# A change to a kernel

A Trainium2 kernel in raw Bass. Each change is traced through the code before it is run; then its result is given, and at the end why.

## The inputs

From the reference program:

~~~python
D_MODEL = 1024
BATCH = 1
SEQ = 256
DEPTH = 2
GRID_W = 64
CTX_LEN = 256
MIX_WIDTH = D_MODEL
N_BRANCH = 3
EPS = 1e-6
ROPE_THETA = 10000.0
SSD_HEAD_DIM = 64
SSD_HEADS = MIX_WIDTH // SSD_HEAD_DIM
SSD_GROUPS = 4
SSD_HPG = SSD_HEADS // SSD_GROUPS
SSD_STATE = 128
SSD_CONV = 5
SSD_CHUNK = 128
SSD_CONV_DIM = MIX_WIDTH + 2 * SSD_GROUPS * SSD_STATE
SSD_PROJ = MIX_WIDTH + SSD_CONV_DIM + 2 * SSD_HEADS
RWKV_HEAD_DIM = 64
RWKV_HEADS = MIX_WIDTH // RWKV_HEAD_DIM
RWKV_DECAY_LORA = 64
RWKV_AAA_LORA = 64
RWKV_GATE_LORA = 128
RWKV_GN_EPS = 64e-5
RWKV_PROJ = 3 * MIX_WIDTH + RWKV_DECAY_LORA + RWKV_AAA_LORA + RWKV_GATE_LORA
RWKV_SPLITS = [MIX_WIDTH, 2 * MIX_WIDTH, 3 * MIX_WIDTH, 3 * MIX_WIDTH + RWKV_DECAY_LORA, 3 * MIX_WIDTH + RWKV_DECAY_LORA + RWKV_AAA_LORA]
NA_HEAD_DIM = 64
NA_HEADS = MIX_WIDTH // NA_HEAD_DIM
NA_ROWS = 8
NA_COLS = 16
NA_QBLK = 16
NA_PROJ = 3 * MIX_WIDTH
GATE_PROJ = N_BRANCH * D_MODEL
MOE_GROUPS = 4
MOE_EXPERTS_PER_GROUP = 4
~~~

The reference program's inputs, by name, type and shape:

~~~text
x: float32 [1, 256, 1024]
c: float32 [1, 1024]
ctx: float32 [1, 256, 1024]
c_ctx: float32 [1024]
w_mod: float32 [2, 1024, 6144]
b_mod: float32 [2, 6144]
norm1_w: float32 [2, 1024]
norm2_w: float32 [2, 1024]
w_in: float32 [2, 1024, 12576]
ssd_conv_w: float32 [2, 5, 2048]
ssd_conv_b: float32 [2, 2048]
ssd_dt_bias: float32 [2, 2, 16]
ssd_a_log: float32 [2, 2, 16]
ssd_d: float32 [2, 16]
ssd_norm_w: float32 [2, 1024]
rwkv_mu: float32 [2, 3328]
rwkv_w0: float32 [2, 2, 1024]
rwkv_w2: float32 [2, 2, 64, 1024]
rwkv_a0: float32 [2, 2, 1024]
rwkv_a2: float32 [2, 2, 64, 1024]
rwkv_g2: float32 [2, 128, 1024]
rwkv_k_k: float32 [2, 1024]
rwkv_k_a: float32 [2, 1024]
rwkv_r_k: float32 [2, 16, 64]
rwkv_ln_w: float32 [2, 1024]
rwkv_ln_b: float32 [2, 1024]
na_rpb: float32 [2, 16, 15, 31]
w_branch: float32 [2, 3, 1024, 1024]
w_out: float32 [2, 1024, 1024]
moe_w_group: float32 [2, 1024, 4]
moe_b_group: float32 [2, 4]
moe_w_expert: float32 [2, 1024, 16]
moe_b_expert: float32 [2, 16]
moe_w_gate: float32 [2, 16, 1024, 768]
moe_w_up: float32 [2, 16, 1024, 768]
moe_w_down: float32 [2, 16, 768, 1024]
final_norm_w: float32 [1024]
~~~

## The kernel

This version passes the check below. Parts that the changes do not touch are left out, as marked.

~~~python
from collections import namedtuple
from contextlib import ExitStack, contextmanager
import numpy as np
import concourse.bass as bass
from concourse import mybir
F32 = mybir.dt.float32
ALU = mybir.AluOpType
ACT = mybir.ActivationFunctionType
AX = mybir.AxisListType
P = 128
D = 1024
KT = D // P
LC = 256
TT = 512
NT = TT // P
# ... lines 16 to 51 left out
def constants():
# ... lines 53 to 68 left out
    tok = np.arange(256)
# ... lines 70 to 77 left out
    before = (j[:, None] < j[None]).astype(np.float32)
    bd = {n: (j[:, None] // n == j[None] // n).astype(np.float32) for n in (16, 32, 64)}
    eye64 = np.eye(64, dtype=np.float32)
# ... lines 81 to 85 left out
    put("eye64", np.tile(eye64, (2, 1)))
# ... lines 87 to 93 left out
    first = np.clip(col - 8, 0, 48)
# ... lines 95 to 101 left out
class Steps:
    def __init__(self, eng, sem, turn=0, per=0, before=0):
        self.eng, self.sem, self.base, self.per, self.n = eng, sem, turn * per if per else 0, per, before
        self.before = before
    def put(self, ins):
        ins.then_inc(self.sem, 1)
        self.n += 1
    def settle(self):
        self.eng.wait_ge(self.sem, self.base + self.n)
    def do(self, ins):
        self.put(ins)
        self.settle()
    def end(self):
        assert self.n - self.before == self.per, f"a turn takes {self.n - self.before} steps, not {self.per}"
# ... lines 116 to 133 left out
def const(k, name):
    at, n = CONSTS[name]
    return k.const[:, at:at + n]
# ... lines 137 to 174 left out
        for dst, src in slab_parts(k, k.plans[0], h):
# ... lines 176 to 196 left out
def modulation(k):
    nc, l = k.nc, k.layer
    with ExitStack() as st:
# ... lines 200 to 203 left out
        ring = st.enter_context(nc.sbuf_tensor(f"mod_ring{l}", [P, 4, 4, 1024], F32))
# ... lines 205 to 210 left out
        sq = st.enter_context(nc.sbuf_tensor(f"sq_first{l}", [P, 2, TT], F32))
        rinv = st.enter_context(nc.sbuf_tensor(f"rinv_first{l}", [P, TT], F32))
        sums = k.bank[5]
        k.ssq = st.enter_context(nc.sbuf_tensor(f"ssq_first{l}", [P, TT], F32))
# ... lines 215 to 395 left out
def norm_first(k, flag):
    nc, l = k.nc, k.layer
    with ExitStack() as st:
        s = st.enter_context(phase(nc, DENSE + " updated moved square summed root normed affine"))
        sq = st.enter_context(nc.sbuf_tensor(f"sq_first{l}", [P, 3, TT], F32))
        rinv = st.enter_context(nc.sbuf_tensor(f"rinv_first{l}", [P, TT], F32))
# ... lines 402 to 442 left out
class ModAhead:
    RING = 4
    def __init__(self, k, layer, blocks, ring, sums, turned, part, silu, selector):
        self.k, self.layer, self.first, self.n, self.ring, self.silu, self.selector = k, layer, blocks[0], len(blocks), ring, silu, selector
# ... lines 447 to 454 left out
    def add(self, v, do, i, loaded, free):
# ... lines 456 to 458 left out
        for c in range(2):
            by = self.silu[:, kt, c:c + 1]
# ... lines 461 to 470 left out
    def sums(self, bank):
        nc = self.k.nc
        for j in range(4):
            parts = self.part.rearrange("p c b (m j) -> p j (c b m)", j=4)[:, j]
# ... lines 475 to 482 left out
        for which, (name, first) in enumerate((("norm1", 8), ("norm2", 32))):
# ... lines 484 to 487 left out
def residual_out(k, t0):
    nc, l = k.nc, k.layer
    with ExitStack() as st:
        s = st.enter_context(phase(nc, STREAM + " updated square summed"))
        sq = st.enter_context(nc.sbuf_tensor(f"sq_out{l}", [P, 2, TT], F32))
        block = st.enter_context(nc.Block())
        banks = [b[:, t0:] for b in k.bank[0:4]]
# ... lines 495 to 525 left out
def ssd_mix(k, xbc, wdt, par, y, t0):
# ... lines 527 to 532 left out
    with ExitStack() as st:
# ... lines 534 to 541 left out
        H, tmp, yo = sb("H", 2, 2, 3, 256), sb("offs", 2, 4, 64), sb("yo", 2, 256)
        rot, cosu = (H[:, 1, d, 0:2] for d in range(2))
        flat = W[:].rearrange("p a d h c -> p (a d h c)")
        raw = flat[:, 0:4 * (LC + 4)].rearrange("p (a s c) -> p a s c", a=2, s=2)
# ... lines 546 to 554 left out
        A, OFF, S, Y, CB = k.bank[0:2], k.bank[2], (k.bank[6], k.bank[3]), k.bank[4:6], k.bank[7]
# ... lines 556 to 810 left out
        def _(v):
            tt, stt = nc.vector.tensor_tensor, nc.vector.scalar_tensor_tensor
# ... lines 813 to 849 left out
            def scaled(u):
# ... lines 851 to 855 left out
                if len(both) == 2:
                    if u:
                        v.wait_ge(s.added, u)
                    tt(tmp[:], off, grow, ALU.mult).then_inc(s.scaled, 1)
# ... lines 860 to 891 left out
            def taps(n):
                v.wait_ge(s.padded, n + 1)
                out = cv[:, n % 2]
                for i in range(5):
                    w, src = col(k, "conv_w", 16 * i + of[n]), raw[:, n % 2, :, i:i + LC]
# ... lines 897 to 900 left out
            def sines(j):
# ... lines 902 to 904 left out
                tt(rot[:, j % 2], k.bank[4 + j % 2][:, 0:LC], const(k, "sin"), ALU.mult).then_inc(s.sines, 1)
# ... lines 906 to 944 left out
def bias_rows(k, bias, f):
    for h in range(2):
        for q in range(2):
            for rr in range(2):
                r = 2 * q + rr
                src = k.d.na_bias[k.layer, 2 * f + h, 3 - r:7 - r].rearrange("i c k -> c i k")
                yield bias[64 * rr:64 * rr + 64, f % 2, 2 * h + q, LC:].rearrange("p (r c) -> p r c", r=4), src
def branch_streams(k, t0):
# ... lines 953 to 958 left out
    with ExitStack() as st:
# ... lines 960 to 966 left out
        zs, sq, ssq, rinv = sb("zs", 2, TT), sb("sq_gate", 2, TT), sb("ssq_gate", TT), sb("rinv_branch", TT)
# ... lines 968 to 975 left out
        raw = qk[:].rearrange("p a c -> p (a c)")[:, 0:4 * (LC + 2)].rearrange("p (j a c) -> p j a c", j=2, a=2)
# ... lines 977 to 980 left out
        first = (t0, 0)
        sums = k.bank[4][:, 0:n]
        S, T, Y = k.bank[0:4], k.bank[4:6], k.bank[6:8]
# ... lines 984 to 989 left out
        def _(sp):
            def ask(place, at):
                sp.dma_start(k.ring[:, place], w[:, :, at:at + 512]).then_inc(loaded[place], 16)
# ... lines 993 to 996 left out
            def ask_bias(f):
                for to, src in bias_rows(k, bias, f):
                    sp.dma_start(to, src).then_inc((s.bias0, s.bias1)[f % 2], 16)
# ... lines 1000 to 1055 left out
        def _(pe):
# ... lines 1057 to 1069 left out
            def queries_and_keys():
                for j in range(16):
# ... lines 1072 to 1076 left out
                    if j == 1:
                        pe.wait_ge(s.summed, KT - 1)
                        nc.tensor.matmul(sums, const(k, "ones"), ssq[:, t0:], start=True, stop=True).then_inc(s.sum, 1)
            def values():
                for j in range(8):
# ... lines 1082 to 1084 left out
                    pe.wait_ge(*((s.qk_out, j + 13) if j < 4 else (s.root, 1)))
# ... lines 1086 to 1126 left out
            def turn_y(u):
                if u:
                    pe.wait_ge(s.ysaved, 2 * u)
                    nc.tensor.transpose(Y[u % 2][:, P:2 * P], ysb[:, (u - 1) % 2], const(k, "ident")).then_inc(s.ready, 1)
# ... lines 1131 to 1174 left out
        def _(act):
            ac = nc.scalar.activation
            def square(j):
                act.wait_ge(s.multiplied, j + 1)
                if j >= 3:
                    act.wait_ge(s.summed, j - 2)
                ac(sq[:, j % 2, t0:] if j else ssq[:, t0:], y[:, j, t0:], ACT.Square).then_inc(s.square, 1)
# ... lines 1182 to 1190 left out
            def queries_and_keys():
                for j in range(16):
                    act.wait_ge(s.qk_done, j + 1)
                    ac(qk[:, j, first[j // 8]:], k.bank[j % 4][:, first[j // 8]:], ACT.Copy).then_inc(s.qk_out, 1)
# ... lines 1195 to 1197 left out
            def values():
                for j in range(8):
                    act.wait_ge(s.v_done, j + 1)
                    ac(vtok[:, j % 4, 512 * (j // 4):512 * (j // 4) + 512], k.bank[j], ACT.Copy).then_inc(s.v_out, 1)
# ... lines 1202 to 1211 left out
            def turned(j):
# ... lines 1213 to 1216 left out
                ac(pt[:, j % 3].rearrange("p t c -> p (t c)")[:, 0:keys(q)], T[j % 2][:, 0:keys(q)], ACT.Copy).then_inc(s.turned_out, 1)
            def low_inputs():
                act.wait_ge(s.low_vec, 1)
                for j in range(2):
                    act.wait_ge(s.low_done, j + 1)
                    ac(raw[:, j, :, 1:1 + LC], three(T[j], 2), ACT.Copy).then_inc(s.low_raw, 1)
# ... lines 1223 to 1246 left out
        def _(v):
            tt = nc.vector.tensor_tensor
            mod = Steps(v, s.mod_vec)
            def add_square(j):
                v.wait_ge(s.square, j + 1)
                if j >= 2:
                    v.wait_ge(s.summed, j - 1)
                tt(ssq[:, t0:], ssq[:, t0:], sq[:, j % 2, t0:], ALU.add).then_inc(s.summed, 1)
            def gate_and_norm():
# ... lines 1256 to 1263 left out
                v.wait_ge(s.root, 2)
# ... lines 1265 to 1336 left out
            do = Steps(v, s.low_vec)
            v.wait_ge(s.scores, 2 * NU)
            do.do(nc.vector.memset(raw, 0.0))
            for t in range(KT - 1):
                second_merge(t)
            for j in range(2):
                v.wait_ge(s.low_done, 2)
                v.wait_ge(s.low_raw, j + 1)
                token_shift(nc, do, raw[:, j], three(low[:, j], 2), col(k, ("mu_wa", "mu_g")[j]))
            second_merge(KT - 1)
def rwkv_parts(k):
    place = [k.ring[:, h].rearrange("p kt c -> p (kt c)") for h in range(2)]
# ... lines 1349 to 1360 stand in the diff
def token_shift(nc, do, raw, out, mu):
    mid = raw[:, :, 1:1 + LC]
    do.do(nc.vector.tensor_tensor(out, raw[:, :, 0:LC], raw[:, :, 2:2 + LC], ALU.add))
# ... lines 1364 to 1384 left out
def stage_counts():
    made, a, v, evacuations, out = [0, 0], 0, 0, [], []
    for stage in STAGES:
# ... lines 1388 to 1392 left out
                a += how == "copy"
                v += how != "copy"
        evacuations.append(takes)
# ... lines 1396 to 1402 stand in the diff
def rwkv_heads(k, y, t0):
    nc, l = k.nc, k.layer
    n = TT - t0
    TURNS = KT
    NC = 8
    LOOPED = TURNS - 2
    first_out = t0 // 64
    out_chunks = range(first_out, NC)
    segs = slice(t0 // LC, 2)
    with ExitStack() as st:
# ... lines 1413 to 1419 stand in the diff
        parts = rwkv_parts(k)
        w3, lora, g2, raw, ld, kk, tmp, low = parts.w3, parts.lora, parts.g2, parts.raw, parts.ld, parts.kk, parts.tmp, parts.low
        rkv, cc, bb, ks = sb("rkv", 3, TT), sb("cc", 2, 2, TT), sb("bb", 2, 2, TT), sb("ks", TT)
        bv, yb = sb("bv", TT), sb("yb", TT)
        pall, pc, ln = sb("pall", KT, N_RCOL + 7), sb("pc", N_RCOL + 7), sb("ln", 2)
        half, em, gg, fixed = sb("half", 2, NC), sb("em", 2, NC), sb("gg", 2, NC), sb("fixed", 2)
        gm = sb("gm", 2, 4, NC, 64)
        second_w3 = gm[:].rearrange("p h j c t -> p (h j c t)")[:, 0:3 * D].rearrange("p (j kt c) -> p j kt c", j=3, kt=KT)
        inv = [sb(f"inv{h}", 7, NC, 64) for h in range(2)]
        bkt, ag, vt = sb("bkt", 2, 2, NC, 64), sb("ag", 2, NC, 2, 64), sb("vt", 2, NC, 64)
        rp = sb("rp", 2, NC, 64)
        sg = bkt[:, 0].rearrange("p j c t -> p j (c t)")
        ce, ci, aa = cc[:, 0], cc[:, 1], bb[:, 0]
        r, kf, vv = (rkv[:, j] for j in range(3))
        block = st.enter_context(nc.Block())
        win = k.d.w_in[l].rearrange("(kt p) c -> p kt c", p=P)
        one = lambda ap: ap.rearrange("p (o c) -> p o c", o=1)
# ... lines 1437 to 1449 stand in the diff
        def mask(name, swapped):
            return const(k, name)[:, 64 * swapped:64 * swapped + 64]
        def slot(h, name):
            return inv[h][:, SLOT[name]]
        yq = slot(0, "o").rearrange("p c t -> p (c t)")
        wu = [inv[h][:, 0:2].rearrange("p a c t -> p (a c t)").rearrange("p (c t) -> p c t", c=NC) for h in range(2)]
# ... lines 1456 to 1458 left out
        chunk = lambda c: slice(64 * c, 64 * c + 64)
# ... lines 1460 to 1462 left out
        def _(sp):
            def projection_weights(turn, j, into, done):
                sp.dma_start(into[:, j], win[:, :, C_R + D * j + P * turn:C_R + D * j + P * turn + P]).then_inc(done, 16)
            def lora_weights(turn):
                at = slice(P * turn, P * turn + P)
                sp.dma_start(lora, k.d.wa2[l, :, :, at]).then_inc(s.low_in, 16)
                sp.dma_start(g2, k.d.g2[l, :, at]).then_inc(s.low_in, 16)
# ... lines 1470 to 1488 left out
        def _(pe):
            mm = nc.tensor.matmul
            def cell(bank, to, at, w, left, right, start=True, done=None):
                m = mm(k.bank[bank][H[to], at:at + w], left, right, start=start, stop=True, skip_group_check=True)
                if done is not None:
                    m.then_inc(done, 1)
            def hold(sem, count):
                pe.wait_ge(sem, count)
                pe.sem_inc(s.passed, 1)
            def projection_step(j, kt, w=w3, banks=RAW_BANK):
                m = mm(k.bank[banks[j]][:, WHOLE[j]:], w[:, j, kt], k.h[:, kt, WHOLE[j]:], start=kt == 0, stop=kt == KT - 1)
# ... lines 1500 to 1504 left out
            def decay_and_rate(z, banks):
                mm(k.bank[banks[0]], lora[0:64, z], low[0:64, 0], start=True, stop=True).then_inc(s.wa, 1)
                mm(k.bank[banks[1]], lora[64:128, z], low[64:128, 0], start=True, stop=True).then_inc(s.wa, 1)
            def gate_and_norm(c):
                pe.wait_ge(s.wa_in, c(4, 4))
                mm(k.bank[GATE_BANK][:, 0:n], g2[:], low[:, 1, t0:], start=True, stop=True).then_inc(s.gate, 1)
                pe.wait_ge(s.gate, c(1, 1))
# ... lines 1512 to 1532 stand in the diff
                for c in chunks:
                    for h, z in PAIRS:
                        if c == chunks[0] and z == 0:
                            hold(*free[j, h])
                        cell(GRAM_BANKS[j][h], z ^ h, 64 * c, 64, bb[H[h], j // 2, z, chunk(c)], cc[H[h], j % 2, z, chunk(c)], True,
                             s.gdone if c == NC - 1 else None)
            def gram_turned(b):
                hold(s.tok, b(8, 8))
                for c in range(NC):
                    for h, z in PAIRS:
                        cell(TURNED_BANKS[h], z ^ h, 64 * c, 64, ce[H[h], z, chunk(c)], bb[H[h], 0, z, chunk(c)], True, s.gdone if c == NC - 1 else None)
            def gram_other(b):
                for c in range(NC):
                    for z in range(2):
                        cell(OTHER_BANK, z, 64 * c, 64, bb[H[1], 0, z, chunk(c)], ce[H[1], z, chunk(c)], True, s.gdone if c == NC - 1 else None)
            def bonus(b, ended):
                hold(s.bonus_in, b(1, 1))
                if ended:
                    hold(s.vlog, ended(1, 1))
                mm(k.bank[BONUS_BANK], const(k, "headones"), ks[:], start=True, stop=True).then_inc(s.bonus_d, 1)
# ... lines 1553 to 1630 left out
            def step(b, pos):
                for z in range(2):
                    if pos > 1:
                        hold((s.st0, s.st1)[z], b(6, pos - 1))
                    for h in range(2):
                        cell(CHAIN_BANKS[z], h, 0, 64, mt[z][H[h], ORDER64[z][pos]], state(z, pos)[H[h]], True, (s.ch0, s.ch1)[z])
            def crossing(b, c, kept, filler):
# ... lines 1638 to 1645 left out
                if b:
                    step(b, 3)
                    hold(s.rin, b(2, 2))
# ... lines 1649 to 1652 left out
                    key_turns(c, 1)
                if b:
                    step(b, 4)
# ... lines 1656 to 1669 stand in the diff
                        across(z, 6)
                if c:
                    gram_block(c, 0, range(NC))
                if b:
                    for z in range(2):
                        hold((s.st0, s.st1)[z], b(6, 6))
                        across(z, 7, s.y_done if z else None)
                if c:
                    gram_turned(c)
# ... lines 1679 to 1695 stand in the diff
            def mix(b, c, raws, project):
                at = [0]
                def filler(count):
# ... lines 1699 to 1755 left out
            def proj(t):
                h, j = t // 2 % 2, t % 2
                if t >= 2:
                    pe.wait_ge(s.merged, t - 1)
                for kt in range(KT):
                    m = mm(projs[j][:, 0:n], merge_slab(k, h)[:, 1, kt, P * j:P * j + P], y[:, kt, t0:], start=kt == 0, stop=kt == KT - 1)
# ... lines 1762 to 1772 stand in the diff
                        gate(t + 2)
            first = turn_value(0)
            pe.sem_inc(s.y_done, 2)
# ... lines 1776 to 1798 left out
        def _(act):
            ac = nc.scalar.activation
            def keep(j, c, nth, banks=RAW_BANK):
                act.wait_ge(s.proj, nth)
                act.wait_ge(s.shifted, c(3, (3, 1, 2)[j]))
                ac(raw[:, j, segs if j == 0 else slice(0, 2), 1:1 + LC],
                   k.bank[banks[j]][:, WHOLE[j]:].rearrange("p (a c) -> p a c", c=LC), ACT.Copy).then_inc(s.rawin, 1)
            def keep_middle(c):
                act.wait_ge(s.pcd, c(1, 1))
                for j in (1, 2, 0):
                    ac(three(rkv[:, j], 2), raw[:, j, :, 1:1 + LC], ACT.Identity, scale=p1(KEEP + j)).then_inc(s.mid, 1)
            def decay_and_rate(z, c, banks):
                act.wait_ge(s.wa, c(4, 2 * z + 2))
                ac(ld[:, z], k.bank[banks[0]], ACT.Sigmoid, bias=p1(W0 + z)).then_inc(s.wa_in, 1)
                ac(aa[:, z], k.bank[banks[1]], ACT.Sigmoid, bias=p1(A0 + z)).then_inc(s.wa_in, 1)
            def key_square(c):
                act.wait_ge(s.kfd, c(1, 1))
                ac(tmp, kf, ACT.Square, scale=p1(KK)).then_inc(s.kksq, 1)
            def gate(c, at):
                act.wait_ge(s.gate, c(1, 1))
                ac(y[:, at, t0:], one(k.bank[GATE_BANK][:, 0:n]), ACT.Copy).then_inc(s.gate_in, 1)
# ... lines 1820 to 1823 left out
            def inverse_norm(c):
                act.wait_ge(s.normin, c(1, 1))
                ac(tmp, tmp, ACT.Ln).then_inc(s.less, 1)
                act.wait_ge(s.less, c(1, 1))
                ac(tmp, tmp, ACT.Exp, scale=-0.5, bias=fixed[:, 0:1]).then_inc(s.invn, 1)
            def decay_powers(c):
                act.wait_ge(s.cen, c(1, 1))
                act.wait_ge(s.inner, c(2, 2))
                ac(ld, ci, ACT.Exp, scale=DECAY_SCALE).then_inc(s.grown, 1)
# ... lines 1833 to 1835 left out
            def tokens(b):
                for j in range(2):
                    act.wait_ge(s.tmade, b(16, 4 * j + 4))
                    for h in range(2):
# ... lines 1840 to 1849 stand in the diff
            def gram(b, j, done, chunks):
                act.wait_ge(s.gdone, b(22, done))
                for h in range(2):
                    ac(gm[:, h, j, chunks], eight(k.bank[GRAM_BANKS[j][h]])[:, chunks], ACT.Copy).then_inc(s.gevac, 1)
            def inverse(b, g):
                for h, nth, into, how, bank in EVACUATIONS[g]:
                    if how == "copy":
                        act.wait_ge((s.prod0, s.prod1)[h], b(2 * N_PROD, 2 * nth))
                        ac(slot(h, into), eight(k.bank[bank]), ACT.Copy).then_inc(s.ev_a, 1)
            def gram_times_v(b):
                act.wait_ge(s.g1, b(4, 4))
                for h in range(2):
                    ac(ag[:, h, :, 1], eight(k.bank[GTV_BANKS[h]]), ACT.Copy).then_inc(s.g1in, 1)
            def apply_inverse(b):
                act.wait_ge(s.p2, b(8, 4))
                for h in range(2):
# ... lines 1866 to 1876 stand in the diff
                act.wait_ge(s.vlog, b(1, 1))
                ac(yq[:, t0:], yq[:, t0:], ACT.Exp, scale=-0.5).then_inc(s.root, 1)
            whole, outs = slice(0, NC), slice(first_out, NC)
            def mix(b, c, at, project):
                inverse(b, 0)
                gram(b, 3, 22, outs)
# ... lines 1883 to 1903 left out
                    keep(2, c, b(3, 8))
                apply_inverse(b)
                if c:
# ... lines 1907 to 1913 stand in the diff
                    gram(c, 2, 14, whole)
                    gram(c, 1, 18, outs)
                root(b)
            first = turn_value(0)
            act.wait_ge(s.derived, 1)
            def first_keep(j):
                act.wait_ge(s.proj, j + 1)
                ac(raw[:, j, segs if j == 0 else slice(0, 2), 1:1 + LC],
                   k.bank[FIRST_BANK[j]][:, WHOLE[j]:].rearrange("p (a c) -> p a c", c=LC), ACT.Copy).then_inc(s.rawin, 1)
# ... lines 1923 to 1950 left out
        def _(pool):
            tt = nc.gpsimd.tensor_tensor
            def inner_decays(c):
                pool.wait_ge(s.cen, c(1, 1))
                tt(ce[:, 0], ci[:, 0], ld[:, 0], ALU.subtract).then_inc(s.inner, 1)
                tt(ci[:, 1], ce[:, 1], ld[:, 1], ALU.add).then_inc(s.inner, 1)
            def receptance(c):
                pool.wait_ge(s.shifted, c(3, 3))
# ... lines 1959 to 1961 left out
            def copy_receptance(b):
                pool.wait_ge(s.y_done, b(2, 2))
                pool.wait_ge(s.rdec, b(2, 2))
                pool.sem_inc(s.passed, 1)
                for z in range(2):
                    nc.gpsimd.tensor_copy(rp[:, z], eight(ci[:, z])).then_inc(s.rpd, 1)
            def off_diagonal(h, name):
                tt(slot(h, "o"), gm[:, h, 0], spread(const(k, name)), ALU.mult).then_inc(s.oready, 1)
            def with_mask(b, h, j, nth, name):
                chunks = slice(0, NC) if j == 2 else slice(first_out, NC)
                pool.wait_ge(s.gevac, b(6, nth))
                tt(gm[:, h, j, chunks], gm[:, h, j, chunks], spread(mask(name, h), chunks.stop - chunks.start), ALU.mult).then_inc(s.masked, 1)
            def masks(b, ended):
                pool.wait_ge(s.nevac, b(6, 1))
                tt(slot(0, "XT"), slot(0, "n1"), spread(eye64), ALU.add).then_inc(s.xready, 1)
                pool.wait_ge(s.nevac, b(6, 4))
                tt(slot(1, "XT"), gm[:, 1, 0], spread(const(k, "bd16")), ALU.mult).then_inc(s.xhalf, 1)
                pool.wait_ge(s.xhalf, b(1, 1))
                tt(slot(1, "XT"), slot(1, "XT"), spread(eye64), ALU.add).then_inc(s.xready, 1)
                pool.wait_ge(s.ev_v, b(N_EV_V, 1))
# ... lines 1982 to 1988 stand in the diff
                tt(slot(1, "q1"), slot(1, "n0"), spread(eye64), ALU.add).then_inc(s.plus, 1)
                off_diagonal(1, "off32")
                for h in range(2):
# ... lines 1992 to 2014 left out
        def _(v):
            tt, stt, ts = nc.vector.tensor_tensor, nc.vector.scalar_tensor_tensor, nc.vector.tensor_scalar
# ... lines 2017 to 2020 left out
            def shift_key(f, c):
                f.do(tt(three(kk, 2), raw[:, 1, :, 0:LC], raw[:, 1, :, 2:2 + LC], ALU.add))
                v.wait_ge(s.mid, c(3, 1))
                stt(kf, kk, p1(HALF + 1), kf, ALU.mult, ALU.add).then_inc(s.kfd, 1)
                v.wait_ge(s.kfd, c(1, 1))
                v.sem_inc(s.shifted, 1)
            def shift_sum(f, c, j):
                f.do(tt(three(kk, 2), raw[:, j, :, 0:LC], raw[:, j, :, 2:2 + LC], ALU.add))
            def shift_mix(f, c, nth, j, into):
                v.wait_ge(s.mid, c(3, nth))
                f.do(stt(into, kk, p1(HALF + j), into, ALU.mult, ALU.add))
                v.sem_inc(s.shifted, 1)
# ... lines 2033 to 2035 left out
            def bound_norm(f, c):
                v.wait_ge(s.kkn, c(1, 1))
                ts(tmp, k.bank[NORM_BANK], 1e-24, 65536.0, ALU.max, ALU.mult).then_inc(s.normin, 1)
            def centre(f, c):
# ... lines 2040 to 2050 left out
            def key(f, c, z):
                v.wait_ge(s.sig, c(2, z + 1))
                f.put(tt(bb[:, 1, z], bb[:, 1, z], kf, ALU.mult))
            def away(f, c, z):
                f.put(stt(aa[:, z], kk, -1.0, aa[:, z], ALU.mult, ALU.mult))
            def key_sum(f, c):
                f.put(tt(ks[:], bb[:, 1, 0], bb[:, 1, 1], ALU.add))
            def key_weigh(f, c):
                f.put(stt(ks[:], ks[:], p1(RK), r, ALU.mult, ALU.mult))
            def decayed(c, j, z):
                tt(bb[:, j, z], bb[:, j, z], ld[:, z], ALU.mult).then_inc(s.dec, 1)
            def decayed_left(c, z):
                tt(ce[:, z], ce[:, z], kk, ALU.mult).then_inc(s.dec, 1)
# ... lines 2064 to 2067 left out
            def bonus(m, b):
                v.wait_ge(s.bonus_d, b(1, 1))
                m.do(nc.vector.tensor_copy(ln[:], pc[:, LNW:LNB + 1]))
                stt(bv[:, t0:], k.bank[BONUS_BANK][:, t0:], 0.5, vv[:, t0:], ALU.mult, ALU.mult).then_inc(s.bvd, 1)
                for z, a, e, w in ((0, 0, 1, 7), (1, 1, 0, 3), (1, 5, 4, 3), (1, 0, 7, 1)):
                    m.put(tt(gg[:, z, a:a + w], em[:, z, a:a + w], em[:, z, e:e + w], ALU.mult))
# ... lines 2074 to 2086 stand in the diff
                for h, nth, into, how, bank in EVACUATIONS[g]:
                    if how == "copy":
                        continue
                    v.wait_ge((s.prod0, s.prod1)[h], b(2 * N_PROD, 2 * nth))
                    dst, src = slot(h, into), eight(k.bank[bank])
                    if how == "vcopy":
                        nc.vector.tensor_copy(dst, src).then_inc(s.ev_v, 1)
                    elif how == "add":
                        tt(dst, dst, src, ALU.add).then_inc(s.ev_v, 1)
                    else:
                        tt(dst, src, spread(eye64), ALU.add).then_inc(s.ev_v, 1)
# ... lines 2098 to 2101 left out
            def chunk_moves(b):
                v.wait_ge(s.g3, b(8, 4))
                for z in range(2):
                    tt(mt[z], eight(k.bank[M_BANKS[z]]), spread(eye64), ALU.add).then_inc(s.g3in, 1)
            def chunk_sums(b):
                v.wait_ge(s.g3, b(8, 8))
                for z in range(2):
                    tt(nw[z], eight(k.bank[N_BANKS[z]]), gg[:, z].unsqueeze(2).to_broadcast([P, NC, 64]), ALU.mult).then_inc(s.g3in, 1)
            def read_out(b, z):
                v.wait_ge(s.rpd, b(2, 2))
                v.wait_ge(s.rdone, b(4, 4))
                tt(rp[:, z, first_out:], eight(k.bank[R_BANKS[z]])[:, first_out:], rp[:, z, first_out:], ALU.add).then_inc(s.rin, 1)
            def chain(b, pos):
                if pos == 1:
                    v.wait_ge(s.g3in, b(4, 4))
                for z in range(2):
                    c = ORDER64[z][pos]
# ... lines 2119 to 2130 stand in the diff
                m.do(tt(y[:, at, t0:], one(yb[:, t0:]), y[:, at, t0:], ALU.mult))
            def mix(b, c, m, f, before, ahead):
                inverse(b, 0)
# ... lines 2134 to 2149 left out
                    bound_norm(f, c)
                inverse(b, 4)
                if c:
# ... lines 2153 to 2160 stand in the diff
                    shift_mix(f, c, 2, 2, vv)
                    shift_sum(f, c, 0)
                inverse(b, 7)
# ... lines 2164 to 2169 stand in the diff
                    away(f, c, 0)
                chunk_moves(b)
                if c:
# ... lines 2173 to 2195 left out
                if c:
                    key_weigh(f, c)
                chain(b, 6)
# ... lines 2199 to 2207 stand in the diff
            first = turn_value(0)
            f = Steps(v, s.va, 0, FEATURE_STEPS)
            for t in (raw, gg[:]):
                nc.vector.memset(t, 0.0).then_inc(s.vb, 1)
            nc.vector.memset(fixed[:, 0:1], float(8 * np.log(2.0))).then_inc(s.vb, 1)
            nc.vector.memset(fixed[:, 1:2], GN_EPS).then_inc(s.vb, 1)
            nc.vector.tensor_copy(pall[:, :, 0:N_RCOL], k.rcols[:, l]).then_inc(s.vb, 1)
# ... lines 2215 to 2221 stand in the diff
            sums(f, first, 0)
            sums(f, first, 1)
            centre(f, first)
            v.wait_ge(s.rawin, 3)
            shift_key(f, first)
            for nth, j, into in ((2, 2, vv), (3, 0, r)):
# ... lines 2228 to 2231 left out
            for z in range(2):
                key(f, first, z)
# ... lines 2234 to 2242 left out
                for z in range(2):
                    decayed(first, j, z)
            for z in range(2):
# ... lines 2246 to 2257 stand in the diff
                a = sg[:, t % 2, t0:]
                v.wait_ge(s.sig_done, t + 1)
                v.wait_ge(s.proj_done, t + 1)
# ... lines 2261 to 2263 left out
FRONT = "sum root scaled moved shifted logits vec act over_in ranked indexed last list_turned flagged listed tokens tok_in stored"
def expert_front(k, rt, ws, slots, t0, tok, st, s, on_positions):
    nc, l = k.nc, k.layer
    n_tok = TT - t0
    tiles = list(range(t0 // P, NT))
    nt = len(tiles)
    rinv = st.enter_context(nc.sbuf_tensor(f"rinv_second{l}", [P, n_tok], F32))
# ... lines 2271 to 2276 left out
    pieces = [rinv[:, 32 * nt * i:32 * nt * i + 32 * nt] for i in range(4)]
    pick, at = (x.rearrange("p (a t c) -> p a t c", a=2, t=nt) for x in pieces[0:2])
# ... lines 2279 to 2284 left out
    parts = range(t0 // LC, 2)
# ... lines 2286 to 2290 left out
    def products(pe):
        nc.tensor.matmul(k.bank[0][:, 0:n_tok], const(k, "ones"), k.ssq[:, t0:], start=True, stop=True).then_inc(s.sum, 1)
        pe.wait_ge(ws.router_in, 32)
        for kt in range(KT):
            if kt in by_vector:
                pe.wait_ge(s.shifted, by_vector.index(kt) + 1)
# ... lines 2297 to 2314 left out
    def lists(pe):
# ... lines 2316 to 2318 left out
        nc.tensor.transpose(k.bank[6][0:1, P:2 * P], last[:, 0:1], const(k, "ident")).then_inc(s.list_turned, 1)
    def norm_and_turns(act):
# ... lines 2321 to 2330 left out
        for j, (n, half) in enumerate(halves):
# ... lines 2332 to 2335 left out
            nc.scalar.activation(tok[:, n, 512 * half:512 * half + 512], k.bank[1 + j % 4], ACT.Copy).then_inc(s.tok_in, 1)
    def norm_and_seats(v):
        def shift(i):
# ... lines 2339 to 2343 left out
            ins.then_inc(s.shifted, 1)
        v.wait_ge(s.root, 2)
# ... lines 2346 to 2395 left out
        ts = nc.vector.tensor_scalar
        ts(over[:], comb, 0.0, None, ALU.is_gt).then_inc(s.over_in, 1)
# ... lines 2398 to 2426 left out
class WeightStream:
    def __init__(self, k, st, e):
# ... lines 2429 to 2433 left out
        self.br = st.enter_context(nc.sbuf_tensor(f"rb{l}", [P, 20], F32))
# ... lines 2435 to 2444 left out
    def ask_gu(self, sp, g):
        r, kt, j = g // KT, g % KT, g % self.n_gu
        for w, src in enumerate((self.gate, self.up)):
            sp.dma_start(self.gu[:, j, :, w], src[:, self.E * r:self.E * r + self.E, kt]).then_inc(self.gu_in[j], 16)
# ... lines 2449 to 2459 left out
    def begin(self, sp):
        for dst, src in self.router:
            sp.dma_start(dst, src).then_inc(self.router_in, 16)
# ... lines 2463 to 2487 left out
def experts(k, rt, tok, ws, t0):
# ... lines 2489 to 2492 left out
    with ExitStack() as st:
# ... lines 2494 to 2544 left out
        def _(act):
            ac = nc.scalar.activation
            def take_tokens(r, half):
                act.wait_ge(s.gathered, 2 * r + half + 1)
                ac(xs[:, 4 * half:4 * half + 4].rearrange("p a c -> p (a c)"), k.bank[half], ACT.Copy).then_inc(s.gath_in, 1)
            def take_scatter(r):
                act.wait_ge(s.sturned, r + 1)
                ac(oht[:, r % 2], k.bank[7][:, 0:n], ACT.Copy).then_inc(s.s_in, 1)
# ... lines 2553 to 2556 left out
            for r in range(R):
# ... lines 2558 to 2564 left out
                ac(hid[:, 4:6].rearrange("p a c -> p (a c)"), wide[1][:, 0:256], ACT.Copy).then_inc(s.hid_in, 1)
# ... lines 2566 to 2568 left out
                for half in range(2):
# ... lines 2570 to 2573 left out
                    ac(ys[:, 512 * half:512 * half + 512], outs[half], ACT.Copy).then_inc(s.ys_in, 1)
# ... lines 2575 to 2646 left out
def experts_rows(k, rt, tok, ws):
    nc, l = k.nc, k.layer
    R, C, q = EXPERTS, SLOTS, k.pool_dma
    with ExitStack() as st:
# ... lines 2651 to 2663 left out
        first = tok
# ... lines 2665 to 2745 left out
        def _(act):
            ac = nc.scalar.activation
            def take_tokens(r):
                for half in range(2):
# ... lines 2750 to 2752 left out
                    ac(xs[:, 4 * half:4 * half + 4].rearrange("p a c -> p (a c)"), k.bank[half][:, 0:4 * C], ACT.Copy).then_inc(s.xs_in, 1)
# ... lines 2754 to 2851 left out
def finish(k, flag):
    nc = k.nc
    with ExitStack() as st:
        s = st.enter_context(phase(nc, DENSE + " updated square summed root scaled stored"))
        sq = st.enter_context(nc.sbuf_tensor("sq_final", [P, 3, LC], F32))
        rinv = st.enter_context(nc.sbuf_tensor("rinv_final", [P, LC], F32))
# ... lines 2858 to 2894 left out
def program(nc, d):
    _cleared.clear()
    with ExitStack() as st:
# ... lines 2898 to 2901 left out
        k.first = [st.enter_context(nc.semaphore(f"first_slab{h}")) for h in range(2)]
# ... lines 2903 to 2906 left out
        k.bank = [st.enter_context(nc.psum_tensor(f"bank{i}", [P, 512], F32))[:] for i in range(8)]
        k.x, k.h, k.acc, k.br = (sb(n, [P, KT, TT]) for n in ("x", "h", "acc", "branch"))
        k.ring = sb("ring", [P, 2, KT, 512])
        k.const, k.cols, k.rcols = sb("consts", [P, N_CONST]), sb("cols", [P, DEPTH, N_COL]), sb("rcols", [P, DEPTH, 8, N_RCOL])
# ... lines 2911 to 2913 left out
        for l in range(DEPTH):
# ... lines 2915 to 2931 left out
            with ExitStack() as es:
                each = 1 + t0 // LC
                k.stream = WeightStream(k, es, each)
                k.ssq = es.enter_context(nc.sbuf_tensor(f"ssq_second{l}", [P, TT], F32))
# ... lines 2936 to 2939 left out
                tok = k.br[:].rearrange("p (t a) c -> p t (a c)", t=NT)
# ... lines 2941 to 2956 left out
def layout(i):
# ... lines 2958 to 2967 left out
    parts = [tiles(i["norm1_w"]), tiles(i["norm2_w"]), tiles(i["b_mod"]), tiles(i["ssd_conv_b"]),
# ... lines 2969 to 2998 left out
~~~

## The check

Each version is built for the chip and then run in the instruction-level simulator with its race detector on. The run must end, and the outputs must be finite and agree with the reference within bounds. A version can fail by a data race, a semaphore race, a deadlock, NaN or inf, wrong values, a read of memory that it has not written, or a refusal by the build. The simulator fills memory that was never written with NaN and refuses most reads of bytes that still belong to an earlier tile.

## Change 1, to the kernel above

~~~diff
--- before.py
+++ after.py
@@ -1349,12 +1349,12 @@
     parts, at = State(), 0
     parts.w3 = place[0][:, 0:3 * D].rearrange("p (j kt c) -> p j kt c", j=3, kt=KT)
     parts.low = place[0][:, 3 * D:3 * D + 2 * TT].rearrange("p (j t) -> p j t", j=2)
-    sizes = (6 * (LC + 2), 2 * TT, TT, TT, 2 * P, P)
+    sizes = (6 * (LC + 2), 2 * TT, TT, TT, 2 * P, P, 64)
     pieces = []
     for size in sizes:
         pieces.append(place[1][:, at:at + size])
         at += size
-    parts.raw, parts.ld, parts.kk, parts.tmp, parts.lora, parts.g2 = pieces
+    parts.raw, parts.ld, parts.kk, parts.tmp, parts.lora, parts.g2, parts.centre = pieces
     parts.raw = parts.raw.rearrange("p (j a c) -> p j a c", j=3, a=2)
     parts.ld, parts.lora = (a.rearrange("p (z t) -> p z t", z=2) for a in (parts.ld, parts.lora))
     return parts
@@ -1396,7 +1396,7 @@
         out.append((tuple(made), a, v))
     return evacuations, out, made[0], a, v
 EVACUATIONS, AFTER, N_PROD, N_EV_A, N_EV_V = stage_counts()
-FEATURE_STEPS, MIX_STEPS = 18, 8
+FEATURE_STEPS, MIX_STEPS, SET_UP = 18, 8, 9
 STEP_ORDER = (1, 2, 0)
 def turn_value(turn):
     return lambda n, k=0: n * turn + k
@@ -1413,7 +1413,7 @@
         s = st.enter_context(phase(nc, "w_in0 w_in1 w_in2 second_in dec low_in low_free passed proj rawin derived pcd mid shifted kfd wa wa_in gate gate_in kksq kkn "
                                        "normin invn sig less cen inner grown exps dsum feat rdec bonus_in bonus_d bvd bvr rpd "
                                        "tmade tok gdone nevac gevac masked xhalf xready plus oready prod0 prod1 ev_a ev_v g1 g1in p2 p2a p2v g3 g3in "
-                                       "rdone rin ch0 ch1 st0 st1 y_done ysum mean_d yc sq var_d vlog root va vb "
+                                       "rdone rin ch0 ch1 st0 st1 y_done ysum sq var_d vlog root va vb "
                                        "loaded0 loaded1 gate_done proj_done sig_done product merged"))
         def sb(name, *shape):
             return st.enter_context(nc.sbuf_tensor(f"{name}{l}", [P, *shape], F32))
@@ -1437,13 +1437,13 @@
         H = (slice(0, 64), slice(64, 128))
         eight = lambda ap: three(ap, 8)
         spread = lambda ap, m=NC: one(ap).to_broadcast([P, m, 64])
-        eye64 = const(k, "eye64")
+        eye64, centre64 = const(k, "eye64"), parts.centre
         p1 = lambda j: pc[:, j:j + 1]
         KEEP, HALF, KEEP_A = N_RCOL, N_RCOL + 3, N_RCOL + 6
         WHOLE = (t0, 0, 0)
         FIRST_BANK, RAW_BANK = (6, 7, 1), (7, 7, 6)
         PAIRS = [(h, z) for h in range(2) for z in range(2)]
-        KEY_BANKS, LEFT_BANKS, V_BANKS, BONUS_BANK = ((1, 6), (4, 5)), (1, 6), (4, 5), 3
+        KEY_BANKS, V_BANKS, LEFT_BANKS, BONUS_BANK = ((1, 6), (4, 5)), (1, 6), (4, 5), 3
         GRAM_BANKS, TURNED_BANKS, OTHER_BANK = {0: (1, 6), 2: (2, 6), 1: (4, 0), 3: (5, 1)}, (4, 5), 0
         RATE_BANKS, GATE_BANK, NORM_BANK, GTV_BANKS, P2_BANKS = (2, 0), 2, 0, (2, 0), ((1, 4), (3, 5))
         M_BANKS, N_BANKS, R_BANKS, CHAIN_BANKS, Y_BANK, SUM_BANK = (2, 0), (1, 3), (4, 5), (0, 3), 2, 3
@@ -1512,21 +1512,21 @@
                 pe.sem_inc(s.low_free, 1)
                 pe.wait_ge(s.kksq, c(1, 1))
                 mm(k.bank[NORM_BANK], const(k, "headones"), tmp, start=True, stop=True).then_inc(s.kkn, 1)
-            def turns(banks, src, place):
+            def turns(banks, src, place, by=eye64):
                 for c in range(NC):
                     for h, z in PAIRS:
-                        cell(banks[h], place(h, z), 64 * c, 64, src(z)[H[h], chunk(c)], eye64[H[h]], True, s.tmade if c == NC - 1 else None)
+                        cell(banks[h], place(h, z), 64 * c, 64, src(z)[H[h], chunk(c)], by[H[h]], True, s.tmade if c == NC - 1 else None)
             def key_turns(b, j):
                 hold(s.dec, b(6, 2 * j + 2))
                 turns(KEY_BANKS[j], lambda z: bb[:, j, z], lambda h, z: z ^ h)
+            def value_turns(b):
+                hold(s.shifted, b(3, 2))
+                hold(s.tok, b(8, 2))
+                turns(V_BANKS, lambda z: vv, lambda h, z: z, centre64)
             def left_turns(b):
                 hold(s.dec, b(6, 6))
-                hold(s.tok, b(8, 2))
+                hold(s.tok, b(8, 4))
                 turns(LEFT_BANKS, lambda z: ce[:, z], lambda h, z: z)
-            def value_turns(b):
-                hold(s.shifted, b(3, 2))
-                hold(s.tok, b(8, 4))
-                turns(V_BANKS, lambda z: vv, lambda h, z: z)
             def gram_block(b, j, chunks):
                 free = {(0, 0): (s.tok, b(8, 5)), (0, 1): (s.tok, b(8, 6)), (2, 0): (s.tok, b(8, 8)), (2, 1): (s.nevac, b(6, 2)),
                         (1, 0): (s.nevac, b(6, 3)), (1, 1): (s.nevac, b(6, 4)), (3, 0): (s.nevac, b(6, 5)), (3, 1): (s.nevac, b(6, 6))}
@@ -1656,14 +1656,14 @@
                     for z in range(2):
                         across(z, 4)
                 if c:
-                    left_turns(c)
+                    value_turns(c)
                 if b:
                     filler(2)
                     step(b, 5)
                     for z in range(2):
                         across(z, 5)
                 if c:
-                    value_turns(c)
+                    left_turns(c)
                 if b:
                     step(b, 6)
                     for z in range(2):
@@ -1679,17 +1679,12 @@
                     gram_other(c)
                     if b:
                         filler(2)
-                        mean(b)
+                        variance(b)
                     gram_block(c, 2, range(NC))
                     hold(s.rdec, c(2, 2))
                     gram_block(c, 1, out_chunks)
-                    if b:
-                        variance(b)
                     gram_block(c, 3, out_chunks)
                     bonus(c, b)
-            def mean(b):
-                pe.wait_ge(s.ysum, b(1, 1))
-                mm(k.bank[SUM_BANK][:, 0:n], const(k, "headones"), yb[:, t0:], start=True, stop=True).then_inc(s.mean_d, 1)
             def variance(b):
                 pe.wait_ge(s.sq, b(1, 1))
                 mm(k.bank[SUM_BANK][:, 0:n], const(k, "headones"), yq[:, t0:], start=True, stop=True).then_inc(s.var_d, 1)
@@ -1762,11 +1757,10 @@
                 m.then_inc(s.proj_done, 1)
             def last_rows_and_merge(b):
                 gate(0, range(2))
-                mean(b)
+                variance(b)
                 gate(0, range(2, KT))
-                variance(b)
                 gate(1)
-                pe.wait_ge(s.vb, b(MIX_STEPS, MIX_STEPS + 8))
+                pe.wait_ge(s.vb, b(MIX_STEPS, MIX_STEPS + SET_UP))
                 for t in range(KT):
                     proj(t)
                     if t + 2 < KT:
@@ -1840,10 +1834,10 @@
                         ac(bkt[:, h, j], eight(k.bank[KEY_BANKS[j][h]]), ACT.Copy).then_inc(s.tok, 1)
                 act.wait_ge(s.tmade, b(16, 12))
                 for h in range(2):
-                    ac(ag[:, h, :, 0], eight(k.bank[LEFT_BANKS[h]]), ACT.Copy).then_inc(s.tok, 1)
+                    ac(vt[:, h], eight(k.bank[V_BANKS[h]]), ACT.Copy).then_inc(s.tok, 1)
                 act.wait_ge(s.tmade, b(16, 16))
                 for h in range(2):
-                    ac(vt[:, h], eight(k.bank[V_BANKS[h]]), ACT.Copy).then_inc(s.tok, 1)
+                    ac(ag[:, h, :, 0], eight(k.bank[LEFT_BANKS[h]]), ACT.Copy).then_inc(s.tok, 1)
             def bonus_bias(b):
                 act.wait_ge(s.bvd, b(1, 1))
                 ac(bv[:, t0:], bv[:, t0:], ACT.Identity, bias=ln[:, 1:2]).then_inc(s.bvr, 1)
@@ -1866,11 +1860,9 @@
                     ac(wu[h][:, 0:4], three(k.bank[P2_BANKS[h][0]], 4), ACT.Copy).then_inc(s.p2a, 1)
             def y_out(b):
                 act.wait_ge(s.y_done, b(2, 4))
+                ac(yq[:, t0:], k.bank[Y_BANK][:, t0:], ACT.Square).then_inc(s.sq, 1)
                 ac(yb[:, t0:], k.bank[Y_BANK][:, t0:], ACT.Copy).then_inc(s.ysum, 1)
                 nc.scalar.preload_act_table_set("natural_log")
-            def square(b):
-                act.wait_ge(s.yc, b(1, 1))
-                ac(yq[:, t0:], yb[:, t0:], ACT.Square).then_inc(s.sq, 1)
             def root(b):
                 act.wait_ge(s.var_d, b(1, 1))
                 ac(yq[:, t0:], k.bank[SUM_BANK][:, 0:n], ACT.Ln, scale=1.0 / 64, bias=fixed[:, 1:2]).then_inc(s.vlog, 1)
@@ -1907,7 +1899,6 @@
                     decay_powers(c)
                     tokens(c)
                 y_out(b)
-                square(b)
                 if project:
                     keep(0, c, b(3, 9))
                 if c:
@@ -1982,7 +1973,7 @@
                 tt(slot(1, "X"), slot(1, "q0"), spread(eye64), ALU.add).then_inc(s.plus, 1)
                 pool.wait_ge(s.nevac, b(6, 6))
                 if ended:
-                    pool.wait_ge(s.vb, 8 + ended(MIX_STEPS, 6))
+                    pool.wait_ge(s.vb, SET_UP + ended(MIX_STEPS, 6))
                 off_diagonal(0, "off32")
                 pool.wait_ge(s.ev_v, b(N_EV_V, 3))
                 pool.wait_ge(s.prod1, b(2 * N_PROD, 8))
@@ -2074,13 +2065,11 @@
             def taken(b, done, into, bank, by):
                 v.wait_ge(s.gdone, b(22, done))
                 tt(into, eight(k.bank[bank]), spread(by), ALU.mult).then_inc(s.nevac, 1)
-            def gram(b, m, ended):
+            def gram(b):
                 for h in range(2):
                     taken(b, 4, slot(h, "n1"), GRAM_BANKS[0][h], mask("strict16", h))
                 taken(b, 8, slot(0, "n0"), TURNED_BANKS[0], mask("strict16", 1))
                 taken(b, 10, gm[:, 1, 0], OTHER_BANK, mask("strict", 0))
-                if ended:
-                    centred(m, ended)
                 taken(b, 8, slot(1, "n0"), TURNED_BANKS[1], mask("strict16", 0))
                 taken(b, 4, gm[:, 0, 0], GRAM_BANKS[0][0], mask("strict", 0))
             def inverse(b, g):
@@ -2119,12 +2108,9 @@
                     v.wait_ge((s.ch0, s.ch1)[z], b(12, 2 * pos))
                     stt(state(z, pos + 1), k.bank[CHAIN_BANKS[z]][:, 0:64], gg[:, z, c:c + 1], nw[z][:, c], ALU.mult, ALU.add)\
                         .then_inc((s.st0, s.st1)[z], 1)
-            def centred(m, b):
-                v.wait_ge(s.ysum, b(1, 1))
-                v.wait_ge(s.mean_d, b(1, 1))
-                stt(yb[:, t0:], k.bank[SUM_BANK][:, 0:n], -1.0 / 64, yb[:, t0:], ALU.mult, ALU.add).then_inc(s.yc, 1)
             def out(m, b, at):
                 v.wait_ge(s.root, b(1, 1))
+                v.wait_ge(s.ysum, b(1, 1))
                 m.do(tt(yb[:, t0:], yb[:, t0:], yq[:, t0:], ALU.mult))
                 v.wait_ge(s.bvr, b(1, 1))
                 m.do(stt(yb[:, t0:], yb[:, t0:], ln[:, 0:1], bv[:, t0:], ALU.mult, ALU.add))
@@ -2153,8 +2139,6 @@
                     centre(f, c)
                 inverse(b, 5)
                 if c:
-                    key(f, c, 0)
-                    key(f, c, 1)
                     shift_sum(f, c, 2)
                 inverse(b, 6)
                 if c:
@@ -2164,6 +2148,8 @@
                 if c:
                     shift_mix(f, c, 3, 0, r)
                     unit_key(f, c)
+                    key(f, c, 0)
+                    key(f, c, 1)
                 apply_inverse(b)
                 if c:
                     f.settle()
@@ -2199,9 +2185,7 @@
                 if c:
                     features_done(f, c)
                     f.end()
-                    gram(c, m, b)
-                else:
-                    centred(m, b)
+                    gram(c)
             def finish(m, b, at):
                 out(m, b, at)
                 m.end()
@@ -2215,7 +2199,8 @@
             ts(pall[:, :, KEEP:KEEP + 3], k.rcols[:, l, :, MU:MU + 3], -1.0, 1.0, ALU.mult, ALU.add).then_inc(s.vb, 1)
             ts(pall[:, :, HALF:HALF + 3], k.rcols[:, l, :, MU:MU + 3], 0.5, None, ALU.mult).then_inc(s.vb, 1)
             ts(pall[:, :, KEEP_A], k.rcols[:, l, :, KA], -1.0, 1.0, ALU.mult, ALU.add).then_inc(s.vb, 1)
-            v.wait_ge(s.vb, 8)
+            ts(centre64, eye64, -1.0 / 64, None, ALU.add).then_inc(s.vb, 1)
+            v.wait_ge(s.vb, SET_UP)
             v.sem_inc(s.derived, 1)
             nc.vector.tensor_copy(one(pc[:]), pall[:, 0:1, :]).then_inc(s.pcd, 1)
             v.wait_ge(s.pcd, 1)
@@ -2246,12 +2231,12 @@
                 decayed_left(first, z)
             features_done(f, first)
             f.end()
-            gram(first, None, None)
+            gram(first)
             m = None
             for turn in range(TURNS):
                 b, c = turn_value(turn), turn_value(turn + 1) if turn + 1 < TURNS else None
                 before = (m, turn_value(turn - 1), slice(turn - 1, turn)) if turn else None
-                m = Steps(v, s.vb, turn, MIX_STEPS, 8)
+                m = Steps(v, s.vb, turn, MIX_STEPS, SET_UP)
                 mix(b, c, m, Steps(v, s.va, turn, FEATURE_STEPS, FEATURE_STEPS) if c else None, before, slice(turn + 1, turn + 2))
             finish(m, turn_value(TURNS - 1), slice(TURNS - 1, TURNS))
             for t in range(KT):
~~~

### Trace

1. The diff, in order.
   - `rwkv_parts`: a 64-column piece `centre` is added at the end of ring place 1.
   - `SET_UP = 9` replaces the literal 8. Semaphores `mean_d` and `yc` are dropped.
   - `centre64` is named. `V_BANKS` becomes (1, 6) and `LEFT_BANKS` (4, 5).
   - `turns` takes `by`. `value_turns` holds `tok` 2 and `left_turns` holds `tok` 4. Their calls swap in `crossing`.
   - PE: `mean` is removed and `variance(b)` takes its place before `gram_block(c, 2)`. `last_rows_and_merge` follows suit.
   - ACT: `tokens` evacuates `vt` before `ag`. `y_out` squares bank 2 into `yq` (`sq`), then copies it into `yb` (`ysum`). `square` goes.
   - Pool: one wait constant changes.
   - DVE: `centred` goes, `out` waits on `ysum`, the two `key` calls move later, and one `ts` writes `centre64`.

2. Does the new piece fit? 1548 + 1024 + 512 + 512 + 256 + 128 + 64 = 4044 columns, and a ring place holds 8 × 512 = 4096. It fits and overlaps no other piece. The DMAs that later refill ring place 1 are on lines left out, so nothing is concluded about their waits.

3. Is `SET_UP` 9? The `vb` increments are: memsets of `raw` and `gg` (2), `fixed` (2), the `pall` copy (1), KEEP, HALF and KEEP_A (3), and `centre64` (1). That makes 9. `Steps(v, s.vb, turn, MIX_STEPS, SET_UP)`, the Pool wait and the merge wait all use the name. MIX_STEPS remains 1 + 4 from `bonus` and 3 from `out`, which is 8, because `centred` incremented `yc` rather than `vb`.

4. Is `centre64` written before PE reads it? DVE waits `vb` at 9 before its later `sem_inc(s.shifted, 1)`, and `value_turns` holds `s.shifted` at 2. That orders the write before the read. An fp32 add with an immediate from SBUF to SBUF is an ordinary DVE operation.

5. Is the arithmetic right? The turn multiplies `vv` by I − 1/64, which removes the mean over the 64 value positions. Everything after `vt` is linear in the value index, so Y arrives centred. The bonus uses the uncentred `vv` and is added after the norm, as before. The values are sound.

6. Do the turned banks still hand over correctly? Key turns j=0 use (1, 6) and free them at `tok` 2, and the value turns hold `tok` 2. Key turns j=1 use (4, 5) and free them at `tok` 4, and the left turns hold `tok` 4. ACT waits `tmade` 12 and takes V from (1, 6), giving `tok` 5 and 6. It then waits 16 and takes left from (4, 5), giving `tok` 7 and 8. `gram_block(c, 0)` on (1, 6) holds `tok` 5 and 6, and `gram_turned` on (4, 5) holds 8. All of these match. The PE prologue is on lines left out; the `if b:` guards in `crossing` fit a first call without b, so the same swapped order would apply there.

7. Does the later `key` break counting? The number of `f.put` calls is unchanged, and `key` touches `bb[:, 1]` and `kf`, not `kk`, which `shift_sum` and `unit_key` use. An `f.settle()` follows `apply_inverse`. No fault shows in the printed lines.

8. Now the removed `mean`, and the waits that went with it. The old body was `pe.wait_ge(s.ysum, b(1, 1))` and then the matmul. At that time `ysum` was the completion of the only read of `Y_BANK` = 2, ACT's Copy into `yb`. PE therefore passed that point only after bank 2 had been emptied. The replacement is `variance(b)`, with `pe.wait_ge(s.sq, b(1, 1))`.

9. What does `sq` now cover? `y_out` issues `ac(yq[:, t0:], k.bank[Y_BANK][:, t0:], ACT.Square).then_inc(s.sq, 1)`, and only then `ac(yb[:, t0:], k.bank[Y_BANK][:, t0:], ACT.Copy).then_inc(s.ysum, 1)`. Both read bank 2. `sq` reports the first read; the second is queued behind it and is announced by `ysum`, not by `sq`.

10. Who writes bank 2 next? After `variance(b)`, PE runs `gram_block(c, 2, range(NC))` with `GRAM_BANKS[2]` = (2, 6). For turn 0 (b=0, c=1), at chunk 0, h=0, z=0, it holds `free[2, 0]` = `(s.tok, b(8, 8))`. In that function b is the next turn, so the count is 16. PE then writes bank 2, columns 0 to 63, partitions 0 to 63, and the loop goes on to column 511.

11. Does `tok` 16 imply that the Copy is done? In ACT's `mix`, `tokens(c)` stands before `y_out(b)`, so the eighth `tok` of c precedes both reads of bank 2. It does not cover the Copy.

12. Does another wait cover it? `variance` itself only writes bank 3. The `nevac` hold stands at h=1, after the first two writes into bank 2, and it comes from DVE `taken`, which waits on `gdone`. DVE waits on `ysum` only in `out`, which runs as `before` in the next turn or in `finish`. `filler(2)` comes before `variance`. `hold(s.rdec, ...)` comes after `gram_block(c, 2)`. No printed PE wait on `ysum` remains.

13. So ACT's Copy of bank 2 and PE's gram cells into bank 2 are unordered for every turn with a c, which is turns 0 to 6. The Trainium skill's PSUM page says that a TensorE write and a ScalarE read in one bank and quadrant at once raise a collision and spoil the read. The variance matmul takes some time, so actual overlap depends on timing, but no semaphore orders the two.

14. Remaining places. `yq` is slot 0 "o", and its next writer on Pool waits `vb` at `SET_UP + ended(MIX_STEPS, 6)`, after `out` has read it. Bank 3 is read by `root` alone, and `bonus` holds `vlog` before rewriting it. In the last turn `variance` waits `sq`, and no gram follows; the gate banks there are left out.

15. Weighing: space, counts, values and turned-bank handovers hold. The lost `ysum` wait leaves bank 2 open from the first crossing that has both b and c. The forecast is a data race between ACT's Copy into `yb` and `gram_block(c, 2)`, ahead of any wrong value.

Verdict before the run: it fails with a data race (chance of passing: 10 in 100).

### Result

The version failed with a data race.

~~~text
PsumBankConflict: PSUM bank conflict (core 0): PE WRITE(bank2) and the earlier Activation READ(bank2) both use PSUM bank 2, partitions 0-31, and nothing orders them: the earlier instruction is Activation instruction #363 and engine PE is only synchronized with Activation instructions through #362.
Prior Instruction I-15196 : ACT Activation out=[dt.float32@yb0_set:[[512, 128], [1, 512]]] in=[dt.float32@bank2_set:[[512, 128], [1, 512]], 0, 1, 0] func=ActivationFunctionType.Copy  update:S[ysum_4]++1
Current Instruction I-6650 :  PE Matmult out=[dt.float32@bank2_set:[[512, 64], [1, 64]]] in=[dt.float32@cc0_set:[[2048, 64], [1, 64]], dt.float32@bb0_set+1024:[[2048, 64], [1, 64]]] start_tensor_calc=True stop_tensor_calc=True tile_size=(64, 64) tile_position=(0, 0) 
~~~

## Trying a fix

Steps 8 to 13 found this fault. Activation #363 is the `Copy` from bank 2 that signals `ysum`; #362, which PE has reached, is the `Square` behind `sq`. PE's unordered write is the first cell of `gram_block(c, 2, range(NC))`. `variance` has to wait for `ysum` too, which covers both its callers.

~~~diff
--- before.py
+++ after.py
@@ -1688,4 +1688,5 @@
             def variance(b):
                 pe.wait_ge(s.sq, b(1, 1))
+                pe.wait_ge(s.ysum, b(1, 1))
                 mm(k.bank[SUM_BANK][:, 0:n], const(k, "headones"), yq[:, t0:], start=True, stop=True).then_inc(s.var_d, 1)
             def mix(b, c, raws, project):
~~~

The Copy is the later of the two reads of bank 2, and its one `ysum` per turn matches `b(1, 1)`, so every later PE write follows both reads. ACT reaches the Copy without needing `variance`, so no cycle arises. The last turn regains the wait as well. The remaining risk is a fault hidden behind this one: gate banks in left-out lines, the earlier `vt` evacuation, or the moved `key` calls. The old order makes these look safe. Chance of passing: 82 in 100.

The patched version passed the check.

The pass confirms that PE's missing wait on `ysum` was the fault, and the patch cures it; the patched version was not run on a chip. It shows no second fault, but proves no other hunk alone. The `variance` matmul, which reads `yq`, now also waits for the Copy into `yb`. A wait between that matmul and `gram_block(c, 2, range(NC))` would keep that overlap, though the last turn's left-out gate banks would need their own look.

## Why change 1 failed

The rule is from the Trainium skill's PSUM page: TensorE and ScalarE must be kept off one bank and quadrant at once by a semaphore. Before the change, `mean` supplied that through its wait on `ysum`, then the completion of the only read of bank 2 in `y_out`. On a chip an overlap could raise `PSUM_COLLISION` and mostly gives the reader wrong data.

The trace in hindsight. Steps 8 to 12 decided it and hold. The message settles that no left-out line orders the pair. Step 14 is false where it says that bank 3 is read by `root` alone: that holds for the sum from `variance`, but DVE's `bonus`, `chain` and `chunk_sums` also read bank 3 (`BONUS_BANK`, `CHAIN_BANKS`, `N_BANKS`), as does ACT's `apply_inverse` (`P2_BANKS`), which does not touch the verdict. Recounted: 4044 of 4096 columns, nine `vb` increments, eight MIX_STEPS and the `tok` handovers 2, 4, 5 to 8 all hold. Step 6 leaned on a left-out PE prologue, step 2 left the ring refill open and step 14 the gate banks. The patched version adds only one wait in `variance`, and the simulator met no fault in those places; for the gate banks the added wait may itself supply the order, since it stands in the last turn too.

To carry over. When a change removes a step, list the waits that went with it, and check that the waits that remain cover every access by another engine to the PSUM banks that the next instructions touch, not only the first one.
